# A change to a kernel

A Trainium2 kernel in raw Bass. Each change is traced through the code before it is run; then its result is given, and at the end why.

## The inputs

From the reference program:

~~~python
D_MODEL = 1024
BATCH = 1
SEQ = 512
DEPTH = 2
N_MIXERS = 2
EXPAND = 2
D_INNER = EXPAND * D_MODEL
HEAD_SIZE = 64
N_HEADS = D_INNER // HEAD_SIZE
LORA_DECAY = 64
LORA_A = 64
LORA_V = 32
N_LERP = 6
CONV_WIDTH = 3
N_RWKV = (DEPTH + 1) // 2
N_CONV = DEPTH // 2
RMS_EPS = 1e-6
GN_EPS = 64e-5
L2_EPS = 1e-12
DEPTH_2 = 1
CHUNK = 64
CONV_DIM = D_MODEL // 2
CONV_WIDTH_2 = 31
N_HEADS_2 = 8
HEAD_DIM = 64
ATT_DIM = N_HEADS_2 * HEAD_DIM
QBLOCK = 128
D_FF = ((8 * D_MODEL + 3 * 256 - 1) // (3 * 256)) * 256
EPS = 1e-6
IN_COLS = 2 * CONV_DIM + 3 * ATT_DIM + 2 * D_MODEL
_drawn_inputs = setup_inputs
def setup_inputs(seed=0):
    out = dict(first_inputs(seed))
    for name, value in second_inputs(seed + 1).items():
        if name != "x":
            out[name + "_2"] = value
    return out
def setup_inputs(seed=0):
    import zlib
    import numpy as np
    out = dict(_drawn_inputs(seed))
    spreads = {}
    factors = {'a_w1': 3.381,
     'a_w2': 3.38,
     'a_lnw': 3.843,
     'a_lnb': 3.817,
     'conv_ln_b_2': 5.103,
     'b_conv_branch_2': 2.964,
     'b_norm': 3.903}
    for name, (base, spread) in spreads.items():
        noise = np.random.default_rng([zlib.crc32(name.encode()), seed]).standard_normal(out[name].shape)
        drawn = base * np.exp(spread * noise) if base else spread * noise
        out[name] = __import__('jax').numpy.asarray(drawn.astype(out[name].dtype))
    for name, factor in factors.items():
        out[name] = (out[name] * factor).astype(out[name].dtype)
    return out
~~~

## The kernel

This version passes the check below. Parts that the changes do not touch are left out, as marked.

~~~python
from contextlib import ExitStack
import concourse.bass as bass
from concourse import mybir
F32 = mybir.dt.float32
F32R = mybir.dt.float32r
F16 = mybir.dt.float16
BF16 = mybir.dt.bfloat16
ALU = mybir.AluOpType
ACT = mybir.ActivationFunctionType
P = 128
T = 512
D = 1024
DK = D // P
DI = 2048
CI = DI // P
LORA = 64
C = 64
# ... lines 18 to 40 left out
KB = 8
# ... lines 42 to 98 left out
def program(nc, i, out):
    with ExitStack() as ctx:
        at = [16512]
        def place(name, shape, dt, where=None):
            size = 4 if dt in (F32, F32R) else 2
            for n in shape[1:]:
                size *= n
            size = (size + 31) // 32 * 32
            if where is None:
                where = at[0]
                at[0] += size
            return nc.alloc_sbuf_tensor_at(name, shape, dt, offset=where), where, where + size
# ... lines 111 to 114 left out
        ident, _, _ = place("ident", [P, P], F32)
        mean_d, _, _ = place("mean_d", [P, P], F32)
        head_ones, _, _ = place("head_ones", [P, P], F32)
        ones_r, _, _ = place("ones_r", [P, P], F32R)
        masks, _, _ = place("masks", [P, P + C], F32)
        par, _, _ = place("par", [P, 4, P], F32)
        neg_ka, gains_at, _ = place("neg_ka", [P, CI], F32)
        both_gains, square_gain = (place(n, [P, DK], F32, gains_at + 4 * DK * m)[0] for m, n in
                                   enumerate(("both_gains", "square_gain")))
        eps, _, _ = place("eps", [P, 4], F32)
        w_raw, _, _ = place("w_raw", [P, 2, KB, P], F32)
        w_hi, _, _ = place("w_hi", [P, 2, KB, P], F32R)
# ... lines 127 to 133 stand in the diff
        att_drop, _, _ = place("att_drop", [P, P], BF16)
        ident16, _, _ = place("ident16", [P, P], BF16)
        w2_raw, _, _ = place("w2_raw", [P, P], F32)
        w2_hi, _, _ = place("w2_hi", [P, P], F32R)
        w2_lo, _, _ = place("w2_lo", [P, P], F32R)
        xx, x_at, _ = place("xx", [P, DK, T], F32)
        xh, xh_at, _ = place("xh", [P, 2, DK, T], F32R)
        big_at = at[0]
        xl = [place(f"xl{n}", [P, 2, DK, T], F32R)[0] for n in range(3)]
        free_at = at[0]
        hT, hT_at, hT_end = place("hT", [P, DK, T + 1], F32)
# ... lines 145 to 150 stand in the diff
        tile_at = lambda n, lo, k: big_at + n * 32768 + lo * 16384 + k * 4 * T
        par_raw, _, _ = place("par_raw", [P, 4, P], F32, tile_at(0, 1, 3))
        w1_hi, _, _ = place("w1_hi", [P, 2, KB, P], F32R, tile_at(0, 1, 4))
        w1_lo, _, _ = place("w1_lo", [P, 2, KB, P], F32R, tile_at(1, 1, 4))
        w1_raw, _, _ = place("w1_raw", [P, 2, KB, P], F32, tile_at(1, 0, 4))
        l_hi, _, _ = place("l_hi", [P, 2, 2, T], F32R, tile_at(2, 0, 4))
        l_lo, _, _ = place("l_lo", [P, 2, 2, T], F32R, tile_at(2, 1, 4))
        lora, lora_at, _ = place("lora", [P, 2, T], F32R, x_at)
        rows2 = [slice(0, LORA), slice(LORA, 2 * LORA)]
        sum_hi, _, _ = place("sum_hi", [P, T], F32R, lora_at + 4096)
        sum_lo, _, _ = place("sum_lo", [P, T], F32R, lora_at + 6144)
        spot = xh_at
        def over(name, shape, dt=F32):
            nonlocal spot
            t, a, spot = place(name, shape, dt, spot)
            return t
# ... lines 167 to 173 left out
        spot = hT_at
# ... lines 175 to 182 left out
        assert spot == lora_at + 8192
        bmask = over("bmask", [P, 5, C])
        eyes = over("eyes", [P, NCH, C])
        eyes16 = over("eyes16", [P, 4, C], F16)
        two16 = over("two16", [P, P], F16)
        one16 = over("one16", [P, P], F16)
        center = over("center", [P, P])
        head_mean = over("head_mean", [P, P])
        assert spot <= xh_at
        spot = xh_at
        Y = over("Y", [P, CI, T])
        assert spot == big_at
        x_back, _, _ = place("x_back", [P, NT, D], F32, big_at + 24576)
        st_q = [over(f"st_q{n}", [P, 2, NCH, 3, C]) for n in range(2)]
# ... lines 197 to 208 left out
        assert spot == hT_at
# ... lines 210 to 215 left out
        y0, yc, ysq, yr = tmp, [sq[:, 0, :], sq[:, 1, :]], acc, [yr_a, yr_b]
        xT2, _, _ = place("xT2", [P, DK, T], F32, hT_at)
# ... lines 218 to 238 left out
        v_ch = [tmp[:, 0, :], tmp[:, 1, :], acc[:], over("v_last", [P, T])[:]]
        assert spot <= hT_at, (spot, hT_at)
# ... lines 241 to 247 left out
        mixed, _, _ = place("mixed", [P, DK, T], F32, x_at)
        ffo, _, _ = place("ffo", [P, DK, T], F32, xh_at)
        staged, _, _ = place("staged", [P, T // P, D], F32, x_at)
        bank = [ctx.enter_context(nc.psum_tensor(f"bank{n}", [P, T], F32)) for n in range(8)]
# ... lines 252 to 261 left out
        s_const = sem("constants_made")
# ... lines 263 to 311 left out
        s_ones = sem("head_ones_rounded")
# ... lines 313 to 354 left out
        s_yc = sem("output_copied")
        s_out = sem("output_written")
        R = {n: sem(n) for n in (
            "keys_loaded", "values_loaded", "ends_loaded",
# ... lines 359 to 365 stand in the diff
        block = ctx.enter_context(nc.Block())
        def repeat(eng, turns, body, order=None, per=0):
            with eng.Fori(0, turns) as n:
                if order is not None:
# ... lines 370 to 374 left out
        PAIRS = CI // 2
# ... lines 376 to 388 left out
        def when(turn, last):
            return 0 <= turn < last
        def recurrence_tensor(pe):
            mm, tr = nc.tensor.matmul, nc.tensor.transpose
            rows = [slice(0, C), slice(C, P)]
            eyes4 = eyes16[:].rearrange("p c t -> p (c t)")
            def state_output(p, c):
                for a in range(2):
                    for h in range(2):
                        at_ = (4 * a + c % 4) * C
                        mm(bank[7][rows[h], at_:at_ + C], sv[p % 2][rows[h], a, c, h, :],
                           st_q[p % 2][rows[h], a, c, 1, :], start=a == 0, stop=False, skip_group_check=True)
            def chain(p, c, phase):
                b = p % 2
                if phase == 0:
                    for a in range(2):
# ... lines 405 to 410 left out
                        for h in range(2):
                            last = mm(bank[5][rows[h], a * C:(a + 1) * C], st_q[b][:, a, c, 2 * h, :],
# ... lines 413 to 416 left out
                    for a in range(2):
                        for h in range(2):
                            mm(bank[6][rows[h], a * C:(a + 1) * C], ident[rows[h], rows[h]], sv[b][rows[h], a, c, h, :],
                               start=a == 0, stop=False, skip_group_check=True)
                elif phase == 1:
# ... lines 422 to 429 left out
                    for a in range(2):
                        for h in range(2):
                            last = mm(bank[5][rows[h], (2 + a) * C:(3 + a) * C], tt[b][rows[h], a, c, :],
                                      rhs[rows[h], a, :], start=True, stop=True)
                    last.then_inc(R["u_summed"], 1)
                else:
                    for h in range(2):
                        pe.wait_ge(R["u_copied"][h], NCH * p + c + 1)
                    for a in range(2):
                        for h in range(2):
                            last = mm(bank[6][rows[h], a * C:(a + 1) * C], bt[b][:, a, c, rows[h]], sv[b][:, a, c, h, :],
                                      start=False, stop=True, skip_group_check=True)
                    last.then_inc(R["s_summed"], 1)
                    for a in range(2):
                        for h in range(2):
                            at_ = (4 * a + c % 4) * C
                            last = mm(bank[7][rows[h], at_:at_ + C], sv[b][:, a, c, h, :], ra[b][:, a, c, h, :],
# ... lines 447 to 449 left out
            def products(t, n):
# ... lines 451 to 461 left out
                for c in range(4):
                    for h in range(2):
                        last = mm(bank[product_bank(n, h)][:, c * P:(c + 1) * P], st_bc[rows[h], a, 4 * g + c, :, :],
                                  st_q[b][rows[h], a, 4 * g + c, h:h + 2, :], start=True, stop=True)
                last.then_inc(R["products_summed"], 1)
            def transposes(t, n):
# ... lines 468 to 472 left out
                for c in range(4):
                    tr(bank[turned_bank(n, 0)][:, c * P:(c + 1) * P], st_bc[:, a, 4 * g + c, :, :], ident[:])
                for c in range(4):
                    first = (4 * g + c) * C
                    last = tr(bank[turned_bank(n, 1)][:, c * P:(c + 1) * P], st_v[:, a, first:first + P], ident[:])
                last.then_inc(R["turned"], 1)
            def each(n, col0, lhsT, rhs_, start=True, stop=True):
                g = GROUPS[n][1]
                for c in range(4):
                    for hs in rows:
                        last = mm(bank[n][hs, col0 + c * C:col0 + (c + 1) * C], lhsT[hs, 4 * g + c, :],
# ... lines 484 to 486 left out
            def diagonal(n, twice):
                for hs in rows:
                    mm(bank[n][hs, 0:4 * C], (two16 if twice else one16)[hs, hs], eyes4[hs], start=True, stop=False,
# ... lines 490 to 520 left out
            def last_inverse(t):
                for n, (a, g) in enumerate(GROUPS):
                    pe.wait_ge(R["e_copied"][n // 2], 2 * t + n % 2 + 1)
                    for c in range(4):
                        for hs in rows:
                            mm(bank[n][hs, c * C:(c + 1) * C], inv2[a][hs, 0, 4 * g + c, :], eyes16[hs, 0, :],
                               start=True, stop=False, skip_group_check=True)
                        for hs in rows:
                            last = mm(bank[n][hs, c * C:(c + 1) * C], w16[a][hs, 4 * g + c, :],
                                      inv2[a][hs, 1, 4 * g + c, :], start=False, stop=True, skip_group_check=True)
                    last.then_inc(R["t_summed"], 1)
            def x_back_turned(k):
                if k == 0:
                    pe.wait_ge(s_back, 16)
                if k >= 4:
                    pe.wait_ge(s_xt, k - 3)
                for q in range(NT):
                    last = tr(bank[k % 4][:, q * P:(q + 1) * P], x_back[:, q, k * P:(k + 1) * P], ident[:])
                last.then_inc(s_xtr, 1)
            def norm_sum(q, a, squares):
                if not squares:
                    pe.wait_ge(R["y_bank_read"], 2 * q + 2)
                    if q or a:
# ... lines 544 to 552 stand in the diff
                for s in range(3 * NCH):
                    if when(t - 1, PAIRS):
                        chain(t - 1, s // 3, s % 3)
                    if when(t, PAIRS):
# ... lines 557 to 559 left out
                            first_inverse(t)
                        elif S_LEVELS <= s < S_LEVELS + 10:
                            (newton_x if (s - S_LEVELS) % 2 else newton_v)(t, (s - S_LEVELS) // 2 + 1)
                        elif s == S_RESIDUAL:
# ... lines 564 to 571 stand in the diff
            return (2, 0)[n % 2] + h
        def turned_bank(n, k):
            return (0, 2)[n % 2] + k
        def recurrence_evac(eng, h, p, c, phase):
            hs, b = slice(h * C, (h + 1) * C), p % 2
            scaled = (lambda o_, i_, f: nc.vector.tensor_scalar(o_, i_, f, None, ALU.mult)) if h == 0 else \
                     (lambda o_, i_, f: nc.scalar.activation(o_, i_, ACT.Copy, scale=f))
# ... lines 579 to 602 left out
        def recurrence_scalar(act, o):
            A = nc.scalar.activation
            act.wait_ge(s_const, 3)
            def copy(dst, src):
                return A(dst, src, ACT.Copy)
# ... lines 608 to 621 left out
            for t in range(PAIRS + 2):
                b, q = t % 2, t - 2
                for s in range(3 * NCH):
                    if when(t - 1, PAIRS):
                        recurrence_evac(act, 1, t - 1, s // 3, s % 3)
                    if s == 0 and when(q, PAIRS):
                        y_out(q, 1)
                    if s == 12 and when(t - 1, PAIRS):
                        y_out(t - 1, 0)
                    if when(t, PAIRS):
                        if s in (1, 3, 5, 7):
                            turned_out(t, s // 2)
                        elif s == 8:
                            act.wait_ge(R["turned_copied"], TURNED[3] * (t + 1))
                            A(sv[b][C:P, :, 0, 1, :], sv[b][C:P, :, 0, 0, :], ACT.Copy, scale=0.0).then_inc(
# ... lines 637 to 648 left out
                                act.wait_ge(R["e_summed"], 4 * t + n + 1)
                                copy(w16[n][:, 0:4, :], heads(n)).then_inc(R["e_copied"][0], 1)
                        elif s == S_LAST:
                            for n in range(2):
# ... lines 653 to 667 stand in the diff
        def recurrence_vector(dve, o):
            V = nc.vector
            incl, strict = masks[:, 0:C], masks[:, P:P + C]
            dve.wait_ge(s_const, 3)
            TT = V.tensor_tensor
# ... lines 673 to 685 left out
            def first_steps(t, n):
                a, cr, (p0, p1) = group(n)
                dve.wait_ge(R["nix_made"], 8 * t + 2 * n + 2)
                TT(nix16[a][:, cr, :], nix[a][:, cr, :], eyes[:, cr, :], ALU.subtract).then_inc(R["nix16_made"], 1)
                TT(st_q[t % 2][C:P, a, cr, 0, :], p0[C:P, :, 0, :], wide(strict, C, P, 4), ALU.mult)
                TT(st_q[t % 2][0:C, a, cr, 2, :], p1[0:C, :, 1, :], wide(strict, 0, C, 4), ALU.mult)
                dve.wait_ge(R["nix16_made"], 4 * t + n + 1)
                TT(inv2[a][:, 1, cr, :], nix16[a][:, cr, :], bmask[:, 0, :].unsqueeze(1).to_broadcast([P, 4, C]),
                   ALU.mult).then_inc(R["q0_made"], 1)
            def masked(t, n):
                a, cr, (p0, p1) = group(n)
# ... lines 697 to 707 stand in the diff
                        masked(t, s // 2 - 1)
                    if s in (0, 2, 4, 6):
                        negated(t, s // 2)
                    elif s in (1, 3, 5, 7):
# ... lines 712 to 715 left out
                    elif S_LEVELS <= s < S_LEVELS + 10 and (s - S_LEVELS) % 2 == 0:
# ... lines 717 to 719 left out
                        for n, (a, g) in enumerate(GROUPS):
                            dve.wait_ge(R["v_summed"], 20 * t + 4 * (level - 1) + n + 1)
                            dst = w16[a][:, 4 * g:4 * g + 4, :]
                            (TT(dst, heads(n), bmask[:, level, :].unsqueeze(1).to_broadcast([P, 4, C]), ALU.mult)
# ... lines 724 to 736 left out
        def recurrence_gpsimd(gp, o):
            G = nc.gpsimd
            def finish(q, a):
                j = 2 * q + a
                gp.wait_ge(R["y_rstd_made"], j + 1)
                gp.wait_ge(R["ends_loaded"], LOAD_ENDS * (q + 1))
                o(G.tensor_tensor(y2[:], yc[a], yr[a][:], ALU.mult))
                o(G.tensor_scalar(y2[:], y2[:], col("a_lnw", j), col("a_lnb", j), ALU.mult, ALU.add))
                o(G.tensor_tensor(y2[:], y2[:], st_bv[a][:], ALU.add))
                G.tensor_tensor(Y[:, j, :], y2[:], st_g[a], ALU.mult).then_inc(R["y_finished"], 1)
                gp.wait_ge(R["y_finished"], j + 1)
            def low_part(t, a):
                gp.wait_ge(R["nix16_made"], 4 * t + 3 + a)
                o(G.tensor_tensor(nix[a][:], nix[a][:], eyes[:], ALU.subtract))
                G.tensor_tensor(nixlo16[a][:], nix[a][:], nix16[a][:], ALU.subtract).then_inc(R["low_made"], 1)
            for t in range(PAIRS + 2):
                if when(t - 2, PAIRS):
                    finish(t - 2, 0)
                if when(t, PAIRS):
                    low_part(t, 0)
                    low_part(t, 1)
                if when(t - 2, PAIRS):
# ... lines 759 to 776 left out
        def attention_scores(pe, step):
            mm = nc.tensor.matmul
# ... lines 779 to 783 left out
            for m in pair:
                h, n, rows, seen, _ = item(m)
                mm(logits(m), kT[rows, h // 2, n * P:(n + 1) * P], qT[rows, h // 2, seen], start=True, stop=False,
                   skip_group_check=True)
            for m in pair:
                mm(logits(m)[:, 0:P], ident16[:], att_drop[:], start=False, stop=True,
                   skip_group_check=True).then_inc(s_sc2, 1)
        def attention_tensor(pe, gate_part, late_gate):
            mm = nc.tensor.matmul
            def sums(m):
                h, n, _, seen, cols = item(m)
                pe.wait_ge(s_sp, m + 1)
                last = mm(logits(m), att_from[:], att_sp[:, h % 2, cols], start=False, stop=n == NT - 1,
                          skip_group_check=True)
                if n < NT - 1:
                    last = mm(logits(m)[:, P:], att_before[:], att_sp[:, h % 2, ATT_AT[n + 1]:ATT_AT[n + 2]],
                              start=False, stop=True, skip_group_check=True)
                last.then_inc(s_cum, 1)
            def values(pair):
# ... lines 803 to 807 left out
                for n in range(NT):
                    for a in range(2):
                        h = 2 * pair + a
                        last = mm(bank[6 + pair % 2][a * C:(a + 1) * C, n * P:T], vtok[:, n, h * C:(h + 1) * C],
                                  att_a[:, a, ATT_AT[n]:ATT_AT[n + 1]], start=n == 0, stop=n == NT - 1)
                last.then_inc(s_o, 1)
            for step in range(STEPS + 2):
                if step == STEPS + 1:
                    late_gate(GATES_LATE)
                if when(step - 2, STEPS) and (step - 2) % NT == NT - 1:
                    values((step - 2) // NT)
                if when(step - 1, STEPS):
# ... lines 820 to 822 left out
                if when(step + 1, STEPS):
                    attention_scores(pe, step + 1)
        def attention_scalar(act, o, x_high, gate_weights, gate_sigmoid):
            A = nc.scalar.activation
            for step in range(STEPS + 2):
                gate = gate_at(step)
                if when(step, STEPS) and clamped_by_scalar(2 * step):
# ... lines 830 to 837 left out
                for a in range(2):
                    if when(step, STEPS):
# ... lines 840 to 844 left out
                    if when(step - 1, STEPS):
# ... lines 846 to 853 left out
                if when(step - 2, STEPS) and (step - 2) % NT == NT - 1:
                    pair = (step - 2) // NT
                    x_high(X_AT + pair, ah[:, 0, pair, :], pair % 2)
        def attention_vector(dve, o, finish, gate, tap, conv_sum):
            V = nc.vector
            for step in range(STEPS + 2):
                if when(step, STEPS):
# ... lines 861 to 892 left out
                if when(step - 2, STEPS) and (step - 2) % NT == NT - 1:
# ... lines 894 to 896 left out
        def later_panels(sp, panel):
            sp.dma_start(x_back[:], i["x"].rearrange("b (q p) d -> p (b q) d", p=P)).then_inc(s_back, 16)
            sp.wait_ge(R["y_finished"], CI)
# ... lines 900 to 951 left out
        def _(sp):
# ... lines 953 to 1061 left out
            for t in range(PAIRS + 1):
                if t + 1 < PAIRS:
# ... lines 1064 to 1066 left out
                if when(t - 1, PAIRS - 2):
                    sp.wait_ge(R["y_summed"], 2 * (t - 1) + 1)
                    load_q(t + 1, 0)
                if when(t - 1, PAIRS):
                    if t >= 2:
                        sp.wait_ge(R["y_finished"], 2 * (t - 1))
                    load_ends(t - 1)
                if when(t - 1, PAIRS - 2):
# ... lines 1075 to 1078 left out
        def _(gp):
            o = Order(gp, s_gseq)
            gt = nc.gpsimd
            o(gt.memset(ident[:], 0.0))
            o(gt.affine_select(out=ident[:], in_=ident[:], compare_op=ALU.not_equal, fill=1.0, base=0,
                               pattern=[[-1, P]], channel_multiplier=1))
            gt.memset(eps[:, 0:1], RMS_EPS).then_inc(s_ident, 1)
            gt.memset(hT[:, :, 0:1], 0.0).then_inc(s_const, 1)
            o(gt.memset(mean_d[:], 1.0 / D))
            o(gt.memset(head_ones[:], 0.0))
            o(gt.memset(head_ones[0:C, 0:C], 1.0))
            o(gt.memset(head_ones[C:P, C:P], 1.0))
            o(gt.memset(eps[:, 1:2], GN_EPS))
            o(gt.memset(eps[:, 2:3], 0.5 * NSHIFT * LN2))
            o(gt.memset(eps[:, 3:4], RMS_EPS * RMS_EPS))
            o(gt.memset(masks[:], 1.0))
            drop = w2_raw
            for m in (att_from, att_before, drop):
                o(gt.memset(m[:], 0.0 if m is drop else -1.0))
            o(gt.affine_select(out=att_from[:], in_=att_from[:], compare_op=ALU.is_ge, fill=0.0, base=0,
                               pattern=[[-1, P]], channel_multiplier=1))
            o(gt.affine_select(out=att_before[:], in_=att_before[:], compare_op=ALU.is_gt, fill=0.0, base=0,
                               pattern=[[1, P]], channel_multiplier=-1))
            o(gt.affine_select(out=drop[:], in_=drop[:], compare_op=ALU.is_gt, fill=-1e30, base=0,
                               pattern=[[1, P]], channel_multiplier=-1))
            o(gt.tensor_copy(att_drop[:], drop[:]))
            o(gt.tensor_copy(ident16[:], ident[:]))
            for h in range(2):
                hs = slice(h * C, (h + 1) * C)
                incl = masks[hs, 0:P].rearrange("p (a t) -> p a t", a=2)
                o(gt.affine_select(out=incl, in_=incl, compare_op=ALU.is_ge, fill=0.0, base=0,
                                   pattern=[[0, 2], [1, C]], channel_multiplier=-1))
                o(gt.affine_select(out=masks[hs, P:P + C], in_=masks[hs, P:P + C], compare_op=ALU.is_gt,
# ... lines 1112 to 1115 left out
            for n, mu in enumerate((1, 4)):
                cols = slice(n * LORA, (n + 1) * LORA)
                scale = par[:, t_mu, r_mu + mu * DK:r_mu + (mu + 1) * DK].unsqueeze(2).to_broadcast([P, KB, LORA])
                gt.tensor_tensor(w1_raw[:, 1, :, cols], w1_raw[:, 0, :, cols], scale, ALU.mult).then_inc(s_w1m, 1)
            gp.wait_ge(s_const, 1)
            for k in range(1, DK):
                gp.wait_ge(s_hT, k + 1)
                gt.tensor_tensor(xx[:, k, :], hT[:, k, 0:T], hT[:, k, 1:T + 1], ALU.subtract).then_inc(s_xx, 1)
            for t in range(LORA_TURNS):
                for n in range(4):
# ... lines 1126 to 1129 left out
                    gt.tensor_tensor(l_lo[:, n // 2, n % 2, :], xx[:, k, :] if n % 2 else hT[:, k, 1:T + 1],
                                     l_hi[:, n // 2, n % 2, :].bitcast(F32), ALU.subtract).then_inc(s_inlo, 1)
            gp.wait_ge(s_xlo, X_Y)
            o(gt.memset(scanm[:], 1.0))
            o(gt.memset(scanm[:, :, 0:1], 0.0))
            gt.memset(lw[:, :, 0:1], 0.0).then_inc(s_const, 1)
            gp.wait_ge(s_lora, LORA_TURNS)
            o(gt.memset(bmask[:], 1.0))
            for hs in (slice(0, C), slice(C, P)):
                for n, m in enumerate((2, 4, 8, 16, 32)):
                    v = bmask[hs, n, :].rearrange("p (a b) -> p a b", b=m)
                    o(gt.affine_select(out=v, in_=v, compare_op=ALU.is_ge, fill=0.0, base=0,
                                       pattern=[[-m, C // m], [0, m]], channel_multiplier=1))
                    o(gt.affine_select(out=v, in_=v, compare_op=ALU.is_ge, fill=0.0, base=m - 1,
                                       pattern=[[m, C // m], [0, m]], channel_multiplier=-1))
                o(gt.affine_select(out=bmask[hs, 0, :], in_=bmask[hs, 0, :], compare_op=ALU.not_equal, fill=-1.0,
                                   base=0, pattern=[[-1, C]], channel_multiplier=1))
            o(gt.memset(eyes[:], 0.0))
            for h in range(2):
                v = eyes[h * C:(h + 1) * C]
                o(gt.affine_select(out=v, in_=v, compare_op=ALU.not_equal, fill=1.0, base=0,
                                   pattern=[[0, NCH], [-1, C]], channel_multiplier=1))
            o(gt.tensor_copy(eyes16[:], eyes[:, 0:4, :]))
            o(gt.tensor_copy(one16[:], ident[:]))
            o(gt.tensor_scalar(two16[:], ident[:], 2.0, 0.0, ALU.mult, ALU.add))
            o(gt.tensor_scalar(head_mean[:], head_ones[:], 1.0 / C, 0.0, ALU.mult, ALU.add))
            gt.tensor_tensor(center[:], ident[:], head_mean[:], ALU.subtract).then_inc(s_const, 1)
            gp.wait_ge(s_spill, SPILL_MIX + SPILL_TILE * CI)
            recurrence_gpsimd(gp, o)
        @block.scalar
        def _(act):
            o = Order(act, s_aseq)
            A = nc.scalar.activation
            nc.scalar.add_instruction(mybir.InstLoadActFuncSet(
                name=nc.get_next_instruction_name(), act_func_set_id=EXP_LN_SET, ins=[], outs=[]))
            load_params(act, range(1), s_par[0])
            def w_high(n, slot, count, ncol=P, rows=P, nkb=KB):
# ... lines 1167 to 1169 left out
                A(w_hi[0:rows, slot, 0:nkb, 0:ncol], w_raw[0:rows, slot, 0:nkb, 0:ncol], ACT.Copy).then_inc(s_hi, 1)
            def x_high(q, hi, buf):
                act.wait_ge(s_tmp, made(q))
                A(hi, tmp[:, buf, :], ACT.Copy).then_inc(s_xhi, 1)
            def sigmoid(z):
                o(A(z, z, ACT.Exp, scale=-1.0))
                o(A(z, z, ACT.Ln, bias=1.0))
                return A(z, z, ACT.Exp, scale=-1.0)
            def norm(n):
# ... lines 1179 to 1182 left out
                if n == 3:
                    o(A(r_final[:], bank[5][:], ACT.Ln, bias=eps[:, 0:1]))
                    A(r_final[:], r_final[:], ACT.Exp, scale=-0.5).then_inc(s_rs, 1)
# ... lines 1186 to 1188 left out
                ins = A(rstd[:, 1, :], rstd[:, 0, :], ACT.Exp, scale=-0.5)
                if n in DEFERRED_SQUARED:
                    ins = A(rstd[:, 0, :], rstd[:, 0, :], ACT.Exp, scale=-1.0)
                ins.then_inc(s_rs, 1)
            act.wait_ge(s_ident, 1)
            for q in range(NT):
                act.wait_ge(s_xin[q], 16)
                A(sq[:].rearrange("p a t -> p (a t)"), x_raw[:, q, :], ACT.Square,
# ... lines 1197 to 1199 left out
                o(A(r, row_sum[:, q:q + 1], ACT.Ln, bias=eps[:, 0:1], scale=1.0 / D))
                A(r, r, ACT.Exp, scale=-0.5).then_inc(s_rs, 1)
            def first_weights(n):
                if n:
                    act.wait_ge(s_w1m, 2)
                A(w1_hi[:, n, :, :], w1_raw[:, n, :, :], ACT.Copy).then_inc(s_w1hi, 1)
            def lora_input(t, n):
# ... lines 1207 to 1211 left out
                A(l_hi[:, n // 2, n % 2, :], xx[:, k, :] if n % 2 else hT[:, k, 1:T + 1], ACT.Copy).then_inc(s_inhi, 1)
# ... lines 1213 to 1218 left out
            for k in range(DK + 3):
                if k < DK:
                    act.wait_ge(s_tr, k + 1)
                    A(hT[:, k, 1:T + 1], bank[k][:], ACT.Copy, scale=col("a_norm", k)).then_inc(s_hT, 1)
# ... lines 1223 to 1245 left out
            z = acc[rows2[0], :]
            o(A(z, z, ACT.Exp, scale=-2.0))
            o(A(z, z, ACT.Ln, bias=1.0))
            A(z, z, ACT.Exp, scale=-1.0).then_inc(s_lsig, 1)
# ... lines 1250 to 1252 left out
            A(lora[:, 0, :], acc[:], ACT.Copy).then_inc(s_lhi, 1)
            gate(CI // 2 - 1)
            def lora_high(j):
# ... lines 1256 to 1258 left out
                A(w2_hi[:], w2_raw[:], ACT.Copy).then_inc(s_w2hi, 1)
            def mix(t, a, last=False):
# ... lines 1261 to 1264 left out
                A(sqk[:], kk[:], ACT.Square).then_inc(s_sqk, 1)
                if not (isinstance(j, int) and j < 1):
                    act.wait_ge(s_bon, j)
                A(sum_hi[:], kk[:], ACT.Square).then_inc(s_sqhi, 1)
# ... lines 1269 to 1278 left out
                A(pinv[:], cs[:], ACT.Exp, scale=-1.0).then_inc(s_pw, 1)
# ... lines 1280 to 1282 left out
                A(sum_hi[:], rk[:], ACT.Copy).then_inc(s_rkhi, 1)
                act.wait_ge(s_n2m, j + 1)
                o(A(n2[:], n2[:], ACT.Ln, scale=float(2 ** NSHIFT)))
                A(rn[:], n2[:], ACT.Exp, scale=-0.5, bias=eps[:, 2:3]).then_inc(s_rn, 1)
                act.wait_ge(s_unit, n0 + 3)
                A(o_v[:], bank[a][:], ACT.Copy).then_inc(s_free[a], 1)
            def mix_turn(t, last=False):
# ... lines 1290 to 1295 stand in the diff
            recurrence_scalar(act, o)
            act.wait_ge(R["y_summed"], CI)
            for k in range(CI):
                if k in (0, DK):
                    act.wait_ge(R["y_finished"], CI - 1 if k == 0 else CI)
                if k == DK:
                    act.wait_ge(s_xtr, DK)
                A(xl[k // DK][:, 0, k % DK, :], Y[:, k, :], ACT.Copy).then_inc(s_xhi, 1)
# ... lines 1304 to 1306 left out
            def even(base, turns, x=None, n=None, final=False, hi=None, gain=None):
                def turn(t, last=False):
                    for u in range(2):
                        if not (last and u == 1):
                            ahead(base, 2, t, u)
                        if x is not None:
                            act.wait_ge(s_free[u], t + (base // 2 + 1))
                            if hi is not None:
                                A(hi[:, 0, bass.ds(2 * t + u, 1), :], x[:, bass.ds(2 * t + u, 1), :], ACT.Copy,
                                  scale=gain(2 * t + u)).then_inc(s_xhi, 1)
                            act.wait_ge(s_sqa, 2 * t + (squares(n) + u - 1))
                            A(sq[:, u, :], x[:, bass.ds(2 * t + u, 1), :], ACT.Square).then_inc(s_sq, 1)
# ... lines 1319 to 1327 left out
            for half in range(2):
                base = U_CONV + half * (4 * KB + DK)
                def conv(t, first=False):
# ... lines 1331 to 1338 left out
                    A(xl[half][:, 0, bass.ds(t, 1), :], tmp[:, 0, :], ACT.Copy).then_inc(s_xhi, 1)
# ... lines 1340 to 1371 left out
            for j in range(2, CT):
# ... lines 1373 to 1375 left out
                A(glu[:, j, PAD2:], bank[0][:], ACT.Copy).then_inc(s_free[0], 1)
                ahead(U_GLU, 2, j, 1)
                glu_sigmoid(j)
            for n in range(3 * AT):
# ... lines 1380 to 1382 left out
                if n < AT:
                    ins = A(qT[:, n, :], src, ACT.Copy, scale=0.125)
                elif n < 2 * AT:
                    ins = A(kT[:, n - AT, :], src, ACT.Copy)
                else:
                    ins = A(v_ch[n - 2 * AT], src, ACT.Copy)
# ... lines 1389 to 1399 left out
            def layer_norm(step):
                if step == 1:
                    for j in range(CT):
# ... lines 1403 to 1405 left out
                        A(sq[:, j % 2, :], cen[j][:], ACT.Square).then_inc(s_lsq, 1)
                if step == 2:
                    act.wait_ge(s_lnm, 2)
                    o(A(rstd[:, 0, :], bank[4][:], ACT.Ln, bias=eps[:, 0:1], scale=2.0))
                    A(rstd[:, 1, :], rstd[:, 0, :], ACT.Exp, scale=-0.5).then_inc(s_lrs, 1)
                for j in LN_FIRST.get(step, ()):
                    act.wait_ge(s_lz, j + 1)
                    z = silu[j][:]
                    o(A(z, cen[j][:], ACT.Exp, scale=-1.0))
                    o(A(z, z, ACT.Ln, bias=1.0))
                    A(z, z, ACT.Exp, scale=-1.0).then_inc(s_ls, 1)
# ... lines 1417 to 1419 left out
            for q in range(NT):
                act.wait_ge(s_vt, q + 1)
                A(vtok[:, q, :], bank[4 + q][:], ACT.Copy).then_inc(s_vtok, 1)
# ... lines 1423 to 1437 left out
            for k in range(DK + 1):
                if k < DK:
                    act.wait_ge(s_mg, k + 1)
                    A(xl[0][:, 0, k, :], xT2[:, k, :], ACT.Copy, scale=col("norm_ffn_pre_2", k)).then_inc(s_xhi, 1)
                if k:
                    act.wait_ge(s_sqa, squares(5) + k - 2)
                    A(sq[:, (k - 1) % 2, :], xT2[:, k - 1, :], ACT.Square).then_inc(s_sq, 1)
# ... lines 1445 to 1447 left out
            for part, (j0, n) in enumerate(FPARTS):
                dst = xl[1 + part % 2]
                def ffn(t, first=False):
# ... lines 1451 to 1457 left out
                    A(dst[:, 0, bass.ds(t, 1), :], tmp[:, 0, :], ACT.Copy).then_inc(s_xhi, 1)
# ... lines 1459 to 1467 left out
            for k in range(DK):
                act.wait_ge(s_yt, k + 1)
                A(staged[:, :, k * P:(k + 1) * P], blocks(k), ACT.Copy).then_inc(s_yc, 1)
        @block.tensor
        def _(pe):
            mm, tr = nc.tensor.matmul, nc.tensor.transpose
            def three(outp, wh, wl, xhi, xlo, start, stop):
                mm(outp, wh, xlo, start=start, stop=False)
                mm(outp, wl, xhi, start=False, stop=False)
                return mm(outp, wh, xhi, start=False, stop=stop)
# ... lines 1478 to 1487 left out
            def norm(n):
# ... lines 1489 to 1492 left out
                mm(bank[5 if n == 3 else 4][:], mean_d[:], acc2[:] if n == 2 else acc[:], start=True,
                   stop=True).then_inc(s_ms, 1)
            def turn_params(t, bk):
                n = PAR_ROWS[t]
                return tr(bank[bk][:, t * P:t * P + n], par_raw[0:n, t, :], ident[0:n, 0:n])
# ... lines 1498 to 1500 left out
            for q in range(NT):
                pe.wait_ge(s_sqa, 2 * (q + 1))
                for k in range(DK):
                    if q == 0 and k == 7:
                        pe.wait_ge(s_parc, 1)
                    last = tr(bank[k][:, q * P:(q + 1) * P], x_raw[:, q, k * P:(k + 1) * P], ident[:])
# ... lines 1507 to 1562 left out
            def mix(t, a):
# ... lines 1564 to 1571 left out
                for part, (w, x) in enumerate(((w2_hi, 1), (w2_lo, 0), (w2_hi, 0))):
                    for n, hs in enumerate(rows2):
                        last = mm(bank[2 + n][:], w[hs, :], lora[hs, x, :], start=part == 0, stop=part == 2)
# ... lines 1575 to 1579 left out
                mm(bank[4][:], ones_r[:], sum_lo[:], start=True, stop=False)
                mm(bank[4][:], ones_r[:], sum_hi[:], start=False, stop=True).then_inc(s_n2, 1)
                unit(n0 + 2, a, xl[2], free=free[2])
                pe.wait_ge(s_rklo, j + 1)
                mm(bank[5][:], ones_r[:], sum_lo[:], start=True, stop=False)
                mm(bank[5][:], ones_r[:], sum_hi[:], start=False, stop=True).then_inc(s_bon, 1)
            pe.wait_ge(s_xlo, X_Y - 1)
            pe.wait_ge(s_ones, 1)
# ... lines 1588 to 1600 left out
            def spin(count):
                for n in range(count):
                    c = n % 4
                    mm(bank[6][:, c * P:(c + 1) * P], ident[:], mean_d[:], start=True, stop=True)
# ... lines 1605 to 1632 left out
            for q in range(NT):
                for n in range(AT):
                    last = tr(bank[4 + q][:, n * P:(n + 1) * P], v_ch[n][:, q * P:(q + 1) * P], ident[:])
# ... lines 1636 to 1647 left out
            mm(bank[4][:], mean_d[:], acc[:], start=True, stop=True).then_inc(s_lnm, 1)
            for n in range(GATES_LATE + 1, 2 * DK):
                gate2(n)
                if n == GATES_LATE + 2:
                    pe.wait_ge(s_lacc, CT)
                    mm(bank[4][:], mean_d[:], acc[:], start=True, stop=True).then_inc(s_lnm, 1)
# ... lines 1654 to 1668 left out
            def total_square(k):
                pe.wait_ge(s_sq, squares(5) + k + 1)
                mm(bank[4][:], mean_d[:], sq[:, k % 2, :], start=k == 0, stop=k == DK - 1).then_inc(s_sqa, 1)
# ... lines 1672 to 1680 left out
            for k in range(DK):
                pe.wait_ge(s_ffn, k + 1)
                for q in range(NT):
                    last = tr(bank[k][:, q * P:(q + 1) * P], xT2[:, k, q * P:(q + 1) * P], ident[:])
                last.then_inc(s_yt, 1)
        @block.vector
        def _(dve):
            o = Order(dve, s_vseq)
            V = nc.vector
            def w_low(n, slot, ncol=P, rows=P, nkb=KB):
                dve.wait_ge(s_hi, n + 1)
                part = (slice(0, rows), slot, slice(0, nkb), slice(0, ncol))
                V.tensor_tensor(w_lo[part], w_raw[part], w_hi[part].bitcast(F32), ALU.subtract).then_inc(s_lo, 1)
            def x_low(q, lo, hi, buf):
                dve.wait_ge(s_xhi, q + 1)
                V.tensor_tensor(lo, tmp[:, buf, :], hi.bitcast(F32), ALU.subtract).then_inc(s_xlo, 1)
# ... lines 1697 to 1706 left out
            def first_weights(n):
                dve.wait_ge(s_w1hi, n + 1)
                V.tensor_tensor(w1_lo[:, n, :, :], w1_raw[:, n, :, :], w1_hi[:, n, :, :].bitcast(F32),
                                ALU.subtract).then_inc(s_w1lo, 1)
# ... lines 1711 to 1718 left out
            dve.wait_ge(s_const, 1)
            dve.wait_ge(s_hT, 1)
            V.tensor_tensor(xx[:, 0, :], hT[:, 0, 0:T], hT[:, 0, 1:T + 1], ALU.subtract).then_inc(s_xx0, 1)
# ... lines 1722 to 1760 left out
            V.tensor_copy(acc[rows2[1], :], bank[6][rows2[1], :]).then_inc(s_lmax, 1)
            gate(LORA_TURNS)
            dve.wait_ge(s_lsig, 1)
            V.tensor_scalar(acc[rows2[0], :], acc[rows2[0], :], 2.0, -1.0, ALU.mult, ALU.add).then_inc(s_lhid, 1)
# ... lines 1765 to 1769 left out
            V.tensor_tensor(lora[:, 1, :], acc[:], lora[:, 0, :].bitcast(F32), ALU.subtract).then_inc(s_lt, 1)
            dve.wait_ge(s_const, 2)
            def by_chunk(x):
                return x.rearrange("p (c t) -> p c t", c=NCH)
            def lora_low(j):
                dve.wait_ge(s_w2hi, j + 1)
                V.tensor_tensor(w2_lo[:], w2_raw[:], w2_hi[:].bitcast(F32), ALU.subtract).then_inc(s_w2lo, 1)
            def mix(t, a, last=False):
# ... lines 1778 to 1788 left out
                V.tensor_tensor(sum_lo[:], sqk[:], sum_hi[:].bitcast(F32), ALU.subtract).then_inc(s_sqlo, 1)
# ... lines 1790 to 1810 left out
                V.tensor_tensor(sum_lo[:], rk[:], sum_hi[:].bitcast(F32), ALU.subtract).then_inc(s_rklo, 1)
# ... lines 1812 to 1829 left out
            for k in range(DK):
                dve.wait_ge(s_xtr, k + 1)
                if k == DK - 2:
                    dve.wait_ge(R["y_finished"], CI - 1)
                V.tensor_copy(xT2[:, k, :], bank[k % 4][:]).then_inc(s_xt, 1)
            for k in range(CI):
                dve.wait_ge(s_xhi, X_Y + k + 1)
                half = xl[k // DK]
                V.tensor_tensor(half[:, 1, k % DK, :], Y[:, k, :], half[:, 0, k % DK, :].bitcast(F32),
                                ALU.subtract).then_inc(s_xlo, 1)
            def even(base, turns, dst, add, n=None, final=False, low=None, gain=None, x0=None, each=None):
                if n is not None:
                    o(V.memset(acc[:], 0.0))
                def turn(t, last=False):
                    for u in range(2):
# ... lines 1845 to 1850 left out
                        if low is not None:
                            part = bass.ds(2 * t + u, 1)
                            dve.wait_ge(s_xhi, 2 * t + (x0 + u + 1))
                            V.scalar_tensor_tensor(out=low[:, 1, part, :], in0=where, scalar=gain(2 * t + u),
                                                   in1=low[:, 0, part, :].bitcast(F32), op0=ALU.mult,
                                                   op1=ALU.subtract).then_inc(s_xlo, 1)
                        if n is not None:
# ... lines 1858 to 1864 left out
                            V.tensor_tensor(acc[:], acc[:], sq[:, u, :], ALU.add).then_inc(s_sqa, 1)
# ... lines 1866 to 2018 left out
            def layer_norm(step):
                if step == 0:
# ... lines 2021 to 2023 left out
                    V.tensor_tensor(acc[:], acc[:], dconv[2][:], ALU.add).then_inc(s_dc, 1)
                    dve.wait_ge(s_dc, 1)
                    V.tensor_tensor(acc[:], acc[:], dconv[3][:], ALU.add).then_inc(s_dc, 1)
                if step == 1:
# ... lines 2028 to 2031 left out
                    for j in range(CT):
                        dve.wait_ge(s_lsq, j + 1)
                        if j == 0:
                            V.tensor_copy(acc[:], sq[:, 0, :]).then_inc(s_lacc, 1)
                        else:
                            dve.wait_ge(s_lacc, j)
                            V.tensor_tensor(acc[:], acc[:], sq[:, j % 2, :], ALU.add).then_inc(s_lacc, 1)
# ... lines 2039 to 2078 left out
            def ffn_low(k):
                dve.wait_ge(s_xhi, X_H4 + k + 1)
                V.scalar_tensor_tensor(out=xl[0][:, 1, k, :], in0=xT2[:, k, :], scalar=col("norm_ffn_pre_2", k),
                                       in1=xl[0][:, 0, k, :].bitcast(F32), op0=ALU.mult,
                                       op1=ALU.subtract).then_inc(s_xlo, 1)
# ... lines 2084 to 2135 left out
~~~

## The check

Each version is built for the chip and then run in the instruction-level simulator with its race detector on. The run must end, and the outputs must be finite and agree with the reference within bounds. A version can fail by a data race, a semaphore race, a deadlock, NaN or inf, wrong values, a read of memory that it has not written, or a refusal by the build. The simulator fills memory that was never written with NaN and refuses most reads of bytes that still belong to an earlier tile.

## Change 1, to the kernel above

~~~diff
--- before.py
+++ after.py
@@ -127,7 +127,8 @@
         w_lo, _, _ = place("w_lo", [P, 2, KB, P], F32R)
         tmp, _, _ = place("tmp", [P, 2, T], F32)
         sq, _, _ = place("sq", [P, 2, T], F32)
-        acc, _, _ = place("acc", [P, T], F32)
+        acc, acc_at, _ = place("acc", [P, T], F32)
+        var_lo, _, _ = place("var_lo", [P, T], F32R, acc_at)
         rstd, _, _ = place("rstd", [P, 2, T], F32)
         att_from, _, _ = place("att_from", [P, P], F32)
         att_before, _, _ = place("att_before", [P, P], F32)
@@ -145,6 +146,8 @@
         row_sum, _, _ = place("row_sum", [P, NT], F32)
         row_rstd, _, _ = place("row_rstd", [P, NT], F32)
         r_final, _, r_end = place("r_final", [P, T], F32, hT_at + 4 * DK * T)
+        var_hi, _, _ = place("var_hi", [P, T], F32R, hT_at + 4 * DK * T)
+        head_mean_r, _, _ = place("head_mean_r", [P, P], F32R)
         assert r_end <= nc.sbuf_usable_end
         assert at[0] <= nc.sbuf_usable_end, (at[0], nc.sbuf_usable_end)
         x_raw, _, _ = place("x_raw", [P, NT, D], F32, big_at)
@@ -359,7 +362,7 @@
             "products_summed", "products_masked", "turned", "turned_copied", "nix_made", "nix16_made", "q0_made",
             "r0_summed", "r0_copied", "low_made", "v_summed", "v_copied", "x_summed", "x_copied", "x3_copied",
             "e_summed", "t_summed", "rhs_summed", "u_summed", "s_summed", "y_summed", "y_bank_read", "centered",
-            "y_squared", "var_summed", "y_rstd_made", "y_finished")}
+            "y_squared", "y_sq_hi", "y_sq_lo", "var_summed", "y_rstd_made", "y_finished")}
         for n in ("e_copied", "inverse_made", "state_zeroed", "front_loaded", "back_loaded", "rhs_copied", "u_copied",
                   "s_copied"):
             R[n] = [sem(f"{n}{h}") for h in range(2)]
@@ -544,9 +547,11 @@
                         pe.wait_ge(R["y_rstd_made"], 2 * q + a)
                     mm(bank[4][:], center[:], y0[:, a, :], start=True, stop=True).then_inc(R["centered"], 1)
                 else:
-                    pe.wait_ge(R["y_squared"], 2 * q + a + 1)
-                    mm(bank[4][:], head_mean[:], ysq[:], start=True, stop=True).then_inc(R["var_summed"], 1)
+                    pe.wait_ge(R["y_sq_lo"], 2 * q + a + 1)
+                    mm(bank[4][:], head_mean_r[:], var_lo[:], start=True, stop=False)
+                    mm(bank[4][:], head_mean_r[:], var_hi[:], start=False, stop=True).then_inc(R["var_summed"], 1)
             pe.wait_ge(s_const, 3)
+            pe.wait_ge(s_ones, 2)
             pe.wait_ge(s_free[0], U_OUT1 // 2)
             pe.wait_ge(s_free[1], U_OUT1 // 2)
             for t in range(PAIRS + 2):
@@ -564,8 +569,8 @@
                             residual(t)
                         elif s == S_LAST:
                             last_inverse(t)
-                    if when(t - 2, PAIRS) and s in (1, 3, 5, 7):
-                        norm_sum(t - 2, s // 4, s % 4 == 3)
+                    if when(t - 2, PAIRS) and s in (1, 4, 6, 9):
+                        norm_sum(t - 2, s // 5, s in (4, 9))
                     if t == PAIRS + 1 and s < DK:
                         x_back_turned(s)
         def product_bank(n, h):
@@ -653,15 +658,16 @@
                                 act.wait_ge(R["t_summed"], 4 * t + n + 1)
                                 copy(tt[b][:, n, 0:4, :], heads(n)).then_inc(R["inverse_made"][0], 1)
                     if when(q, PAIRS):
-                        if s in (2, 6):
-                            a = s // 6
+                        if s in (2, 7):
+                            a = s // 7
                             act.wait_ge(R["centered"], 2 * q + a + 1)
                             if q:
                                 act.wait_ge(R["y_finished"], 2 * q - 1 + a)
                             o(copy(yc[a], bank[4][:]))
                             A(ysq[:], yc[a], ACT.Square).then_inc(R["y_squared"], 1)
-                        if s in (4, 8):
-                            a = s // 8
+                            A(var_hi[:], yc[a], ACT.Square).then_inc(R["y_sq_hi"], 1)
+                        if s in (5, 10):
+                            a = s // 10
                             act.wait_ge(R["var_summed"], 2 * q + a + 1)
                             o(A(yr[a][:], bank[4][:], ACT.Ln, bias=eps[:, 1:2]))
                             A(yr[a][:], yr[a][:], ACT.Exp, scale=-0.5).then_inc(R["y_rstd_made"], 1)
@@ -697,11 +703,15 @@
                 TT(ra[t % 2][:, a, cr, 0, :], p0[:, :, 1, :], wide(incl, 0, P, 4), ALU.mult)
                 TT(ra[t % 2][:, a, cr, 1, :], p1[:, :, 0, :], wide(incl, 0, P, 4), ALU.mult).then_inc(
                     R["products_masked"], 1)
-            for t in range(PAIRS + 1):
+            for t in range(PAIRS + 2):
                 b = t % 2
                 for s in range(3 * NCH):
                     if when(t - 1, PAIRS):
                         recurrence_evac(dve, 0, t - 1, s // 3, s % 3)
+                    if when(t - 2, PAIRS) and s in (3, 8):
+                        dve.wait_ge(R["y_squared"], 2 * (t - 2) + s // 8 + 1)
+                        dve.wait_ge(R["y_sq_hi"], 2 * (t - 2) + s // 8 + 1)
+                        TT(var_lo[:], acc[:], var_hi[:].bitcast(F32), ALU.subtract).then_inc(R["y_sq_lo"], 1)
                     if not when(t, PAIRS):
                         continue
                     if s in (2, 4, 6, 8):
@@ -1290,6 +1300,7 @@
                 for a in range(2):
                     mix(t, a, last and a == 1)
             A(ones_r[:], head_ones[:], ACT.Copy).then_inc(s_ones, 1)
+            A(head_mean_r[:], head_ones[:], ACT.Copy, scale=1.0 / C).then_inc(s_ones, 1)
             lora_high(0)
             repeat(act, CI // 2 - 1, mix_turn, o, 12)
             mix_turn(CI // 2 - 1, True)
~~~

### Trace

**1. Hunks in order.**
- Placement 1: `acc_at` is kept, and `var_lo` (F32R `[P, T]`, 2048 bytes) lies on `acc`.
- Placement 2: `var_hi` (F32R, 2048 bytes) goes at `hT_at + 4 * DK * T`. `head_mean_r` (F32R `[P, P]`, 512 bytes) takes the running address `at[0]`.
- Semaphores `y_sq_hi` and `y_sq_lo` are added.
- TensorE `norm_sum`: the variance becomes two F32R matmuls into `bank[4]`, and there is a wait on `s_ones` at 2.
- TensorE slots move from 1, 3, 5, 7 to 1, 4, 6, 9.
- ScalarE slots move from 2/6 and 4/8 to 2/7 and 5/10, with an added Square into `var_hi`.
- VectorE: the loop has one more turn, and a subtract at s = 3 and 8 writes `var_lo`.
- ScalarE writes `head_mean_r` from `head_ones` and raises `s_ones`.

**2. Slot arithmetic.** TensorE `s // 5` gives 0, 0, 1, 1 for 1, 4, 6, 9, and squares are at 4 and 9. ScalarE `s // 7` gives 0, 1 for 2, 7, and `s // 10` gives 0, 1 for 5, 10. VectorE `s // 8` gives 0, 1 for 3, 8. All agree on `a`.

**3. Can the new chain deadlock?** For q = 0, a = 0 at t = 2: TensorE centres at s = 1, ScalarE waits `centered` 1 at s = 2 and raises `y_squared` and `y_sq_hi` to 1. VectorE waits for both at s = 3 and raises `y_sq_lo` to 1. TensorE waits for 1 at s = 4, and ScalarE waits `var_summed` 1 at s = 5. For a = 1 the order is s = 6, 7, 8, 9, 10 with values of 2. Each wait is fed by a strictly earlier slot, and the recurrence work of a slot for pair t − 1 precedes the norm part on each engine.
A middle turn, q = 3, uses values 7 and 8 in the same order. The last pair, q = PAIRS − 1, falls at t = PAIRS + 1. VectorE's range is now `PAIRS + 2`, so it reaches that turn, where `when(t - 1, PAIRS)` is false and the later work is skipped by `continue`. The chain completes.

**4. Is the in-place use of `acc` ordered?** `ysq` is `acc`. ScalarE writes it, then `y_squared` lets VectorE read `acc` and write `var_lo` at the same addresses, element for element. The next write of `ysq` (s = 7) comes after ScalarE's own `act.wait_ge(R["var_summed"], 2 * q + a + 1)` at s = 5, which completes only after both matmuls. The same holds from s = 10 to s = 2 of the next turn. The operands are equal-sized 4-byte tensors with one address per element, so an elementwise overlap is exact. That wait closes the reuse for `var_hi` too.

**5. The two matmuls.** The first has `start=True`, the second accumulates with `start=False` on the same 512 columns, one full bank. The Trainium skill's PSUM page says the first matmul clears the written-bits and a later one without the flag adds. Both operands are F32R, and each is written by an instruction under an F32R name. `bank[4]` is read by ScalarE after `var_summed`, and the next centring waits `y_rstd_made`, as before.

**6. `s_ones`.** ScalarE raises it to 1 with `ones_r` and to 2 with `head_mean_r`. The earlier TensorE wait is for 1, and the new one for 2; both increments come from one in-order queue. `head_ones` is made by GpSimd long before, and the preceding line already reads it. Scaling by 1/64 is exact, so the weight is right when written.

**7. Where does `head_mean_r` lie?** The lines around it give the bytes relative to `hT_at`:
- `hT` is `[P, DK, T + 1]` in F32: 8 × 513 × 4 = 16416 bytes, a multiple of 32, so `at[0]` is +16416.
- `row_sum` `[P, NT]` with NT = T / P = 4 pads to 32 bytes: +16416 to +16448.
- `row_rstd` likewise: +16448 to +16480.
- `r_final` has an explicit address, so `at[0]` does not move. It spans +16384 to +18432.
- `var_hi` also has an explicit address, 4 × 8 × 512 = +16384, and spans +16384 to +18432. `at[0]` stays +16480.
- `head_mean_r` therefore spans +16480 to +16992.

The hT line is immediately followed by the lines of the hunk, so nothing is placed between. The 512 bytes of `head_mean_r` lie wholly inside `var_hi`, at its columns 24 to 151.

**8. Is `head_mean_r` rewritten after `var_hi`?** Its only printed writer is `A(head_mean_r[:], head_ones[:], ACT.Copy, scale=1.0 / C)`, once, before `lora_high(0)`. Then, for every j including the first, `A(var_hi[:], yc[a], ACT.Square)` writes all 512 columns. TensorE's two matmuls come after that write by way of `y_sq_hi` and `y_sq_lo`. So from j = 0 the stationary operand holds squares of `yc` for tokens 24 to 151, not the block-diagonal 1/64.

**9. What kind of failure follows?** The overlap is ordered at every step: the early copy and the Square are on ScalarE, the matmuls follow `y_sq_lo`, and the next Square follows `var_summed`. So there is no race on it. The bytes were written, so no uninitialised NaN is read. Both tensors are raw allocations at addresses, and this kernel overlays such tensors widely, for instance `r_final` over `row_sum`; no tile release is involved.
The sum is, for output row m and token t, Σ over k of yc²[k, 24 + m] · yc²[k, t]. It is a sum of nonnegative products up to rounding, and `eps[:, 1:2]` is added before Ln. The result is finite, but it mixes both heads and is scaled by squared activations, nowhere near the mean square. Each `yr` is then a wrong reciprocal deviation, multiplied straight into `Y`.

**10. Remaining places.** `r_final` is written for norm 3, long after the last variance, so its sharing with `var_hi` is harmless. `xT2` ends at +16384 and does not touch `var_hi`. Whether omitted scratch tensors also reach +16480 cannot be told from the printed lines; it would not repair step 8.

**11. Forecast.** The synchronisation holds. The certain fault is the placement: `var_hi` covers `head_mean_r`, and the weight is lost before the first use on every schedule. Every head's group-norm variance is wrong yet finite, with 1/sqrt of it scaling `Y`. Wrong values are forecast; a refusal for reading another tensor's bytes is the lesser possibility.

Verdict before the run: it gives wrong values (chance of passing: 4 in 100).

### Result

The version read memory that it had not written, or went out of bounds.

~~~text
RuntimeError: Attempt to read data for sbuf tensor head_mean_r_84 (id: 41) accessed memory that's potentially conflicting with
  - var_hi_83 (line 110, 
~~~

## Trying a fix

Steps 7 and 8 found it: `head_mean_r_84` (id: 41) is the weight read, `var_hi_83` its overwriter; the message is cut after line 110. The weight needs 512 bytes undisturbed until the last variance; `head_mean` is dead once `s_const` reaches 3. A separate hang is patched too.

~~~diff
--- before.py
+++ after.py
@@ -148,5 +148,4 @@
         r_final, _, r_end = place("r_final", [P, T], F32, hT_at + 4 * DK * T)
         var_hi, _, _ = place("var_hi", [P, T], F32R, hT_at + 4 * DK * T)
-        head_mean_r, _, _ = place("head_mean_r", [P, P], F32R)
         assert r_end <= nc.sbuf_usable_end
         assert at[0] <= nc.sbuf_usable_end, (at[0], nc.sbuf_usable_end)
@@ -191,4 +190,5 @@
         one16 = over("one16", [P, P], F16)
         center = over("center", [P, P])
+        head_mean_r, _, _ = place("head_mean_r", [P, P], F32R, spot)
         head_mean = over("head_mean", [P, P])
         assert spot <= xh_at
@@ -572,6 +572,6 @@
                     if when(t - 2, PAIRS) and s in (1, 4, 6, 9):
                         norm_sum(t - 2, s // 5, s in (4, 9))
-                    if t == PAIRS + 1 and s < DK:
-                        x_back_turned(s)
+                    if t == PAIRS + 1 and 10 <= s < 10 + DK:
+                        x_back_turned(s - 10)
         def product_bank(n, h):
             return (2, 0)[n % 2] + h
@@ -609,4 +609,5 @@
             A = nc.scalar.activation
             act.wait_ge(s_const, 3)
+            A(head_mean_r[:], head_ones[:], ACT.Copy, scale=1.0 / C).then_inc(s_ones, 1)
             def copy(dst, src):
                 return A(dst, src, ACT.Copy)
@@ -1301,5 +1302,4 @@
                     mix(t, a, last and a == 1)
             A(ones_r[:], head_ones[:], ACT.Copy).then_inc(s_ones, 1)
-            A(head_mean_r[:], head_ones[:], ACT.Copy, scale=1.0 / C).then_inc(s_ones, 1)
             lora_high(0)
             repeat(act, CI // 2 - 1, mix_turn, o, 12)
~~~

`s_const` at 3 orders the weight's write after the `center` read of `head_mean`; `s_ones` at 2 orders the matmuls after it. In the last turn `x_back_turned(4)` waited for `s_xt`, raised only after VectorE's s = 8 subtract, which needs the centring at s = 6: a hidden deadlock. Starting the transposes at s = 10 breaks that cycle and fits 24 slots. The remaining risk is an unprinted tensor sharing `var_hi`'s bytes during the recurrence. Chance of passing: 77 in 100.

The patched version passed the check.

The pass confirms the new placement and the later transposes together; neither was tested alone, and the patched version was not run on a chip. The placement is cured and both F32R matmuls stay. "A hidden deadlock" was never shown: it assumes the left-out call of `recurrence_vector` precedes the `xT2` loop, so it is only likely. The patch moves all eight `x_back_turned` calls; calls 0 to 3 wait for no `s_xt`, so that cycle did not require moving them.

## Why change 1 failed

The deciding rule is the check's own: most reads are refused when their bytes have since been written as another tensor's. The run shows that it holds for raw tensors at addresses too. Before the change the weight was the F32 `head_mean`, inside the `over` sequence that ends by `xh_at`, clear of these bytes.

The second fault, not shown by a run, falls under the rule that an in-order engine cannot reach an increment that stands behind its own blocked wait.

A chip would be harmed by the placement too: by the code's order the weight would be squares of `yc` instead of 1/64, giving wrong variances. `r_final` over `row_sum` is an overlay by time, as far as the printed lines show: the early row norms use one, norm 3 the other.

The trace in hindsight. Steps 7 and 8 found the overlap and the overwrite, with correct bytes. Step 9 chose the wrong outcome: "no tile release is involved" assumed that raw allocations escape the ownership test. The check states the refusal without that exception, and it comes before any output is compared. Step 11's forecast of wrong values rests on the same assumption.

Step 3, "The chain completes", is likely false as well, and no run showed it. At t = PAIRS + 1 = 9, TensorE does `x_back_turned(4)` at s = 4, which waits for `s_xt` at 1. If the left-out call of `recurrence_vector` comes before the `xT2` loop, VectorE must first pass its wait at s = 8 for `y_squared` at 16, which needs the centring behind that blocked wait. Step 3 never set the printed `x_back_turned` beside the added turn, and step 11's "The synchronisation holds" rests on it, so it is likely false too. The patched version starts these transposes at s = 10, so it lacks this cycle.

To carry over. When a tensor is placed at an explicit address and another takes the running address, add up both ranges; if they overlap and one is read after the other was written over it, with no new write of its own between, this simulator refuses most such reads, as it did this one, instead of giving wrong values. When an engine's loop gains a turn with waits, check which other engines already wait in that turn for what follows the loop.
